# A change to a kernel

A Trainium2 kernel in raw Bass. Each change is traced through the code before it is run; then its result is given, and at the end why.

## The inputs

From the reference program:

~~~python
D_MODEL = 2048
BATCH = 1
SEQ = 256
DEPTH = 1
GLA_W = 3 * D_MODEL // 8
MLSTM_W = 3 * D_MODEL // 8
SGU_W = D_MODEL - GLA_W - MLSTM_W
GLA_HEADS = 4
GLA_DV = GLA_W // GLA_HEADS
GLA_DK = GLA_DV // 2
GLA_GATE_RANK = 16
GLA_GATE_TAU = 16.0
MLSTM_HEADS = 4
MLSTM_DV = MLSTM_W // MLSTM_HEADS
MLSTM_DK = MLSTM_DV // 2
CONV_WIDTH = 4
SGU_GROUPS = 4
SGU_CH = SGU_W // SGU_GROUPS
SGU_BLOCK = 128
REC_CHUNK = 64
D_FF = -(-8 * D_MODEL // 768) * 256
EPS = 1e-6
kernel_name = "hymba_style_gla_mlstm_gmlp_hybrid"
_drawn_inputs = setup_inputs
def setup_inputs(seed: int = 0) -> dict:
    key = jax.random.key(seed)
    ks = jax.random.split(key, 20)
    L, D = DEPTH, D_MODEL
    nrm = lambda k, shape, scale: jax.random.normal(k, shape, jnp.float32) * scale
    p = sum(_proj_sizes())
    gk = GLA_HEADS * GLA_DK
    mk = MLSTM_HEADS * MLSTM_DK
    return {
        "x": nrm(ks[0], (BATCH, SEQ, D), 1.0),
        "norm_mix": 1.0 + nrm(ks[1], (L, D), 0.1),
        "w_in": nrm(ks[2], (L, D, p), D ** -0.5),
        "gla_a2": nrm(ks[3], (L, GLA_GATE_RANK, gk), GLA_GATE_RANK ** -0.5),
        "gla_ab": nrm(ks[4], (L, gk), 0.1),
        "gla_norm": 1.0 + nrm(ks[5], (L, GLA_W), 0.1),
        "ml_conv": nrm(ks[6], (L, CONV_WIDTH, 2 * mk), CONV_WIDTH ** -0.5),
        "ml_ib": nrm(ks[7], (L, MLSTM_HEADS), 0.1),
        "ml_fb": 3.0 + 3.0 * jax.random.uniform(ks[8], (L, MLSTM_HEADS), jnp.float32),
        "ml_norm": 1.0 + nrm(ks[9], (L, MLSTM_W), 0.1),
        "sgu_ln_g": 1.0 + nrm(ks[10], (L, SGU_W), 0.1),
        "sgu_ln_b": nrm(ks[11], (L, SGU_W), 0.1),
        "sgu_w": nrm(ks[12], (L, SGU_GROUPS, SGU_BLOCK, SGU_BLOCK), SGU_BLOCK ** -0.5),
        "sgu_b": 1.0 + nrm(ks[13], (L, SGU_GROUPS, SGU_BLOCK), 0.1),
        "w_out": nrm(ks[14], (L, D, D), D ** -0.5),
        "norm_ffn": 1.0 + nrm(ks[15], (L, D), 0.1),
        "w_gu": nrm(ks[16], (L, D, 2 * D_FF), D ** -0.5),
        "w_down": nrm(ks[17], (L, D_FF, D), D_FF ** -0.5),
        "norm_final": 1.0 + nrm(ks[18], (D,), 0.1),
    }
def setup_inputs(seed=0):
    import zlib
    import numpy as np
    out = dict(_drawn_inputs(seed))
    spreads = {}
    factors = {'gla_ab': 3.929, 'ml_ib': 64.0, 'sgu_ln_b': 2.737}
    for name, (base, spread) in spreads.items():
        noise = np.random.default_rng([zlib.crc32(name.encode()), seed]).standard_normal(out[name].shape)
        drawn = base * np.exp(spread * noise) if base else spread * noise
        out[name] = __import__('jax').numpy.asarray(drawn.astype(out[name].dtype))
    for name, factor in factors.items():
        out[name] = (out[name] * factor).astype(out[name].dtype)
    return out
~~~

## The kernel

This version passes the check below. Parts that the changes do not touch are left out, as marked.

~~~python
from contextlib import ExitStack
import concourse.bass as bass
from concourse import mybir
F32 = mybir.dt.float32
F32R = mybir.dt.float32r
I8 = mybir.dt.int8
ALU = mybir.AluOpType
ACT = mybir.ActivationFunctionType
AX_X = mybir.AxisListType.X
P = 128
D = 2048
T = 256
NB = T // P
# ... lines 14 to 20 left out
FF = 5632
EPS = 1e-6
KC = D // P
FC = FF // P
GW = 512
UC = 2
R = 4
# ... lines 28 to 32 left out
IN_GROUPS = [(GQ, GW, 0), (GW, GW, GW), (2048, 272, 2048), (1024, GW, 1024), (1536, GW, 1536),
# ... lines 34 to 36 left out
UPG = KC // UC
UPD = FC // UC
NG_IN, NG_OUT, NG_FF, NG_DN = len(IN_GROUPS), D // GW, FF // GW, D // GW
# ... lines 40 to 50 stand in the diff
AT_IF, AT_RAW, AT_AM, AT_MB = 66, 74, 78, 87
CONV_AT = [79, 84, 88, 93]
# ... lines 53 to 59 stand in the diff
LAST = 3
OUT_ORDER = [(n, k) for n in (0, 1) for k in MIX_A + MIX_C] + [(n, k) for n in (0, 1) for k in MIX_B] \
    + [(n, k) for n in (2, 3) for k in range(UPG)]
OUT_DONE = [U_OUT + max(i for i, (m, _k) in enumerate(OUT_ORDER) if m == n) + 1 for n in range(NG_OUT)]
SUMMED = 9
def down_order():
    out, q, v = [], U_DN, V_DN
    odd = [1, 3, 5, 7, 9, 11, 13, 15, 17, 19]
    for half in range(2):
        lead = odd[:2] if half == 0 else []
        between = odd[len(lead):len(lead) + SUMMED - 1]
        rest = sorted(set(range(UPD)) - set(range(0, 2 * SUMMED, 2)) - set(lead) - set(between))
        groups = [("pair", k) for k in lead]
        for i in range(SUMMED):
            groups.append(("seven", 2 * i))
            if i < SUMMED - 1:
                groups.append(("pair", between[i]))
        alone = (2, LAST)[half]
        groups += [("pair", k) for k in rest[:-alone]]
        groups += [("left", k) for k in rest[-alone:]] + [("right", k) for k in rest[-alone:]]
        for kind, k in groups:
# ... lines 81 to 86 left out
for _kind, _half, _k, _q, _v in DOWN:
    SLOT_OF[_q] = _v
    if _kind in ("pair", "seven"):
# ... lines 90 to 96 left out
def hybrid_layer(nc, x, norm_mix, w_in, gla_a2, gla_ab, gla_norm, ml_conv, ml_ib, ml_fb, ml_norm,
                 sgu_ln_g, sgu_ln_b, sgu_w, sgu_b, w_out, norm_ffn, w_gu, w_down, norm_final, out):
    ctx = ExitStack()
    with ctx:
# ... lines 101 to 103 left out
        def sem(name):
            if name not in sems:
                sems[name] = ctx.enter_context(nc.semaphore(name))
            return sems[name]
# ... lines 108 to 127 left out
        raw = sb("raw", [P, R, UC * GW], align=1024)
        w_hi = sb("w_hi", [P, R, UC * GW], F32R)
        w_lo = sb("w_lo", [P, R, UC * GW], F32R)
        wide = ExitStack()
        hT_hi = sb("hT_hi", [P, KC, T], F32R, wide)
        hT_lo = sb("hT_lo", [P, KC, T], F32R, wide)
# ... lines 134 to 138 left out
        x1 = sb("x1", [P, NB, D], where=resid)
        resid.close()
        ff_sum = sb("ff_sum", [P, 2, UC, GW])
        ff_hi = sb("ff_hi", [P, UC, 4, P], F32R)
        ff_lo = sb("ff_lo", [P, UC, 4, P], F32R)
# ... lines 144 to 164 left out
        actT_hi = sb("actT_hi", [P, FC, T], F32R, late, align=1024)
        actT_lo = sb("actT_lo", [P, FC, T], F32R, late, align=1024)
# ... lines 167 to 173 left out
        actT_lo32 = sb("actT_lo32", [P, FC, T], F32, plain, align=1024)
# ... lines 175 to 192 left out
        def a21(t, g0, g1):
            return t[:, 0:4 * SUMMED, :].rearrange("p (g c) t -> p g c t", c=4)[:, g0:g1, 0, P:2 * P]
        def summands(g0, g1):
# ... lines 196 to 201 stand in the diff
            return tok[:, b, GV:GV + GW]
        mraw = gwork[:, 0:2 * H * PAD].rearrange("p (g t) -> p g t", g=2 * H)
        cumf = cum[:, :, :].rearrange("p h t -> p (h t)")
        qTf = qT[:, :, :].rearrange("p h t -> p (h t)")
        kTf = kT[:, :, :].rearrange("p h t -> p (h t)")
        acc = ctx.enter_context(nc.psum_tensor("acc", [P, 4, GW], F32))
        mx = ctx.enter_context(nc.psum_tensor("mx", [P, 4, GW], F32))
        loaded = [sem(f"w_loaded{s}") for s in range(R)]
        hi_ready, lo_ready, unit_used = sem("w_hi_ready"), sem("w_lo_ready"), sem("unit_used")
        def weights(w, row0, c0, width):
            return w[row0:row0 + UC * P, bass.ds(c0, width)].rearrange("(k p) n -> p k n", p=P)
        block = ctx.enter_context(nc.Block())
        @block.sync
        def _(sp):
            def load(w, u, slot, row0, c0, width, first=False):
                if not first:
                    sp.wait_ge(lo_ready, u - R + 1)
                sp.dma_start(raw[:, slot, 0:UC * width].rearrange("p (k n) -> p k n", k=UC),
                             weights(w, row0, c0, width)).then_inc(loaded[slot], 16)
            def load_x(b, part):
                c0, width = X_PARTS[part]
                sp.dma_start(xin[:, b, c0:c0 + width],
                             x[b * P:(b + 1) * P, c0:c0 + width]).then_inc(sem(f"x_loaded{b}{part}"), 16)
            load_x(0, 0)
            sp.dma_start(rowsN[:, :], norm_mix.rearrange("(c p) -> c p", p=P)).then_inc(sem("norm_loaded"), 16)
            for u in range(U_OUT):
# ... lines 228 to 230 left out
                c0, width, _at = IN_GROUPS[u // UPG]
                if u == 0:
                    sp.dma_start(raw[:, 0, 0:GW], w_in[0:P, 0:GW]).then_inc(sem("w_first_upper"), 16)
                    sp.dma_start(raw[:, 0, GW:2 * GW], w_in[P:2 * P, 0:GW]).then_inc(loaded[0], 16)
                else:
                    load(w_in, u, u % R, (u % UPG) * UC * P, c0, width, first=u < R)
            u = U_OUT
            for n, k in OUT_ORDER:
                load(w_out, u, u % R, k * UC * P, n * GW, GW)
                u += 1
# ... lines 241 to 251 stand in the diff
                    else:
                        load_ff(j, k, i, kind == "up")
            def load_down(n, k, q):
                sp.wait_ge(lo_ready, SLOT_OF.get(q - R, V_DN + q - R - U_DN) + 1)
                sp.dma_start(raw[:, q % R, :].rearrange("p (k n) -> p k n", k=UC),
                             weights(w_down, k * UC * P, n * GW, GW)).then_inc(loaded[q % R], 16)
            for kind, half, k, q, _v in DOWN:
                if kind in ("pair", "seven"):
# ... lines 260 to 263 left out
            def store(b, q):
                sp.dma_start(out[b * P:(b + 1) * P, q * GW:(q + 1) * GW],
                             x1[:, b, q * GW:(q + 1) * GW]).then_inc(sem("y_stored"), 16)
            for q in range(2):
                sp.wait_ge(sem("y0_by_dve"), q + 1)
                store(0, q)
            for q in range(2):
                sp.wait_ge(sem("y0_by_act"), q + 1)
                store(0, 2 + q)
            sp.wait_ge(sem("y1_by_dve"), 1)
            store(1, 0)
            sp.wait_ge(sem("y1_by_act"), 1)
            store(1, 2)
            sp.wait_ge(sem("y1_by_dve"), 2)
            store(1, 1)
            sp.wait_ge(sem("y_stored"), 16 * 4 * NB)
        @block.gpsimd
        def _(pool):
# ... lines 282 to 343 left out
            rsqrt_mean(rs_h, ms_h, tot_h, D, EPS, sem("rs_h_ready"))
            pool.wait_ge(sem("residual_added"), 2 * NG_OUT)
            for b in range(NB):
                pool.dma_start(x1_kept[b * P:(b + 1) * P, :], x1[:, b, :]).then_inc(sem("x1_stored"), 16)
            pool.wait_ge(unit_used, V_DN)
            pool.wait_ge(sem("gate_used"), 2 * NG_FF)
            pool.wait_ge(sem("x1_stored"), 16 * NB)
            for b in range(NB):
                pool.dma_start(x1[:, b, :], x1_kept[b * P:(b + 1) * P, :]).then_inc(sem("x1_back"), 16)
            pool.dma_start(nf_row[:, :], norm_final.partition_broadcast(P)).then_inc(sem("nf_loaded"), 16)
            for b in range(NB):
                pool.wait_ge(sem("ms_f_ready"), b + 1)
# ... lines 356 to 358 left out
        def _(act):
            act.dma_start(xin[:, 1, 0:X_PARTS[0][1]], x[P:2 * P, 0:X_PARTS[0][1]]).then_inc(sem("x_loaded10"), 16)
            act.wait_ge(sem("ident_ready"), 1)
            act.activation(stat[:, 88:89], ident[:, 0:1], ACT.Copy).then_inc(sem("table_warm"), 1)
            def high(u, slot, width, uses, fresh=False):
                act.wait_ge(loaded[slot], uses)
                if not fresh:
                    act.wait_ge(unit_used, u - R + 1)
                act.activation(w_hi[:, slot, 0:UC * width], raw[:, slot, 0:UC * width], ACT.Copy)\
                   .then_inc(hi_ready, 1)
            def transposed_high(bank, c, dst, scale, done):
                for i in range(2):
                    act.activation(dst[:, c + i, :], mx[:, bank, i * T:(i + 1) * T], ACT.Copy, scale=scale(c + i))\
# ... lines 372 to 375 left out
            def evacuate(g):
                _c0, width, at = IN_GROUPS[g]
                act.wait_ge(unit_used, (g + 1) * UPG)
# ... lines 379 to 412 left out
            for b in range(KC // 2):
                act.wait_ge(sem("xT_psum"), b + 1)
                transposed_high(b % 4, 2 * b, hT_hi, lambda c: cols[:, c:c + 1], sem("hT_hi_ready"))
                if b == 0:
                    act.wait_ge(sem("w_first_upper"), 16)
                    act.activation(w_hi[:, 0, 0:GW], raw[:, 0, 0:GW], ACT.Copy).then_inc(sem("w_first_hi"), 1)
# ... lines 419 to 422 left out
            for u in range(UPG, U_FF):
# ... lines 424 to 461 left out
                if u == AT_RAW + 4:
                    act.wait_ge(sem("ml_raw_psum"), 1)
                    act.wait_ge(sem("ml_pad"), 1)
                    act.activation(mraw[:, 0:H, 3:3 + T], mx[0:DK, 0:2, :].rearrange("p k (h t) -> p (k h) t", t=T),
                                   ACT.Copy).then_inc(sem("ml_q_raw"), 1)
# ... lines 467 to 498 left out
                if u == AT_O_B + 3:
                    act.wait_ge(sem("ml_o"), 1)
                    act.activation(den.rearrange("p (k h) -> p k h", h=2), mx[:, :, 2 * DV:2 * DV + 2], ACT.Copy)\
# ... lines 502 to 511 left out
            def gate_silu(used, gates_read=None):
                act.wait_ge(unit_used, used)
                if gates_read is not None:
                    act.wait_ge(sem("act_ready"), gates_read)
# ... lines 516 to 525 stand in the diff
                    if k == 3:
                        out_squares(NG_OUT - 1)
                    if k == 6:
                        out_high(NG_OUT - 1)
                    if k == 11:
                        act.wait_ge(sem("rs_h_ready"), 1)
                        gate_silu(U_FF + UPG)
# ... lines 533 to 552 stand in the diff
                        ff_high(j, i + 1, v + 1, GW)
# ... lines 554 to 566 stand in the diff
                               accum_out=ss_f[:, b * NG_DN + n:b * NG_DN + n + 1]).then_inc(sem("f_squared"), 1)
                act.wait_ge(sem("f_squared"), 2 * n + b + 1)
            def down_squares(n):
                for b in range(NB):
                    down_square(n, b)
            def down_high(v, q, c0=0):
                act.wait_ge(loaded[q % R], 16 * (q // R + 1))
                act.wait_ge(unit_used, v - R + 1)
                act.activation(w_hi[:, v % R, c0:UC * GW], raw[:, q % R, c0:UC * GW], ACT.Copy).then_inc(hi_ready, 1)
            def sum_high(v, src, made):
                act.wait_ge(sem("w_sums"), made)
                act.wait_ge(unit_used, v - R + 1)
                act.activation(w_hi[:, v % R, :], src[:, :, :].rearrange("p k n -> p (k n)"), ACT.Copy).then_inc(hi_ready, 1)
            def summand_high(g0, g1):
                act.wait_ge(unit_used, V_DN)
                act.wait_ge(sem("act_lo"), NG_FF - 1)
                for hi, _lo, s in summands(g0, g1):
                    act.activation(hi, s, ACT.Copy).then_inc(sem("s_hi_ready"), 1)
# ... lines 585 to 602 left out
            def scaled(b, q, done):
                y = x1[:, b, q * GW:(q + 1) * GW]
                act.activation(y, y, ACT.Copy, scale=rs_f[:, b:b + 1]).then_inc(done, 1)
# ... lines 606 to 617 left out
        def _(dve):
            chain = [0]
            def step(ins):
                chain[0] += 1
                ins.then_inc(sem("dve_chain"), 1)
            def settle():
                dve.wait_ge(sem("dve_chain"), chain[0])
            def low(u, slot, width):
                dve.wait_ge(hi_ready, u + 1)
                dve.tensor_tensor(w_lo[:, slot, 0:UC * width], raw[:, slot, 0:UC * width],
                                  w_hi[:, slot, 0:UC * width].bitcast(F32), ALU.subtract).then_inc(lo_ready, 1)
# ... lines 629 to 708 left out
            for u in range(UPG, U_FF):
# ... lines 710 to 792 left out
                if u in CONV_AT:
# ... lines 794 to 798 left out
                    for tap in range(1, 4):
                        for c, dst in pair:
                            dve.wait_ge(sem("dve_chain"), chain[0] - 1 if tap < 3 or c % 2 == 0 else chain[0])
                            w = cols96[:, H + 8 * tap + c:H + 8 * tap + c + 1]
                            ins = dve.scalar_tensor_tensor(out=dst, in0=mraw[:, c, tap:tap + T], scalar=w, in1=dst,
# ... lines 804 to 825 left out
                for at, buf, col, name in ((AT_V, gl_v, 0, "v"), (AT_U, gl_u, MQ, "u")):
                    for b in range(NB):
# ... lines 828 to 833 left out
                        if u == at + 4 + b:
                            dve.wait_ge(sem(f"gelu_tanh_{name}"), b + 1)
                            ins = dve.scalar_tensor_tensor(out=src, in0=buf(b), scalar=1.0, in1=src,
# ... lines 837 to 916 left out
            def activate_folded(groups, used):
                for b in range(NB):
                    if b == 0:
                        dve.wait_ge(sem("up_block0"), groups)
                        dve.wait_ge(sem("up_folded"), groups * 2)
                    else:
                        dve.wait_ge(unit_used, used)
                    dve.tensor_tensor(up_part(b), acc[:, 2 + b, :], up_part(b), ALU.add).then_inc(sem("up_whole"), 1)
                    if b == 0:
                        dve.wait_ge(sem("gate_used"), groups * 2 + 2)
                        dve.wait_ge(sem("actT_psum"), groups)
                    dve.wait_ge(sem("up_whole"), groups * 2 + (b - 1))
                    dve.scalar_tensor_tensor(out=act_tok[:, b, :], in0=up_part(b), scalar=rs_h[:, b:b + 1],
                                             in1=gate_s[:, b, :], op0=ALU.mult, op1=ALU.mult)\
                       .then_inc(sem("act_ready"), 1)
            def activate(used, gates_done):
                dve.wait_ge(unit_used, used)
                dve.wait_ge(sem("gate_used"), gates_done)
                for b in range(NB):
# ... lines 936 to 961 stand in the diff
                dve.wait_ge(sem("x1T_psum"), NG_OUT)
                dve.wait_ge(sem("h2T_lo_ready"), KC)
                full = ff_sum[:, 0, :, :].rearrange("p k n -> p (k n)")
                tiles = full.rearrange("p (k c b n) -> p k c b n", k=UC, c=2, b=NB)
                a11, a21_, a12_, a22_ = (tiles[:, :, c, b, :] for c in range(2) for b in range(NB))
                s1, s3, s2, s4 = (ff_sum[:, 1, :, :].rearrange("p k (s n) -> p k s n", s=4)[:, :, i, :] for i in range(4))
                step(dve.tensor_tensor(full, hT_hi[:, 0:4, :].rearrange("p c t -> p (c t)").bitcast(F32),
                                       hT_lo[:, 0:4, :].rearrange("p c t -> p (c t)").bitcast(F32), ALU.add))
                settle()
                dve.tensor_tensor(s1, a21_, a22_, ALU.add).then_inc(sem("ff_sums_made"), 1)
                dve.tensor_tensor(s3, a11, a21_, ALU.subtract).then_inc(sem("ff_sums_made"), 1)
                dve.wait_ge(sem("ff_sums_made"), 1)
# ... lines 974 to 984 stand in the diff
                    low(U_FF + k, k % R, GW)
                    if k == 3:
                        out_add(NG_OUT - 1)
# ... lines 988 to 990 left out
                        dve.tensor_reduce(out=tot_h, in_=ss_h.rearrange("p (b n) -> p b n", b=NB), axis=AX_X,
                                          op=ALU.add).then_inc(sem("tot_h_ready"), 1)
                    if k == 11:
# ... lines 994 to 1045 stand in the diff
                        ff_sum_low(j, 0, v + 2)
                        ff_sum_low(j, 1, v + 3)
                    if kind == "gate" and k == 4:
# ... lines 1049 to 1069 stand in the diff
                else:
                    dve.wait_ge(unit_used, used)
                dst = x1[:, b, n * GW:(n + 1) * GW]
                dve.tensor_tensor(dst, acc[:, 2 * (n % 2) + b, :], dst, ALU.add).then_inc(sem("residual_added"), 1)
# ... lines 1074 to 1079 left out
            def down_low(v, q, c0=0):
                dve.wait_ge(hi_ready, v + 1)
                dve.tensor_tensor(w_lo[:, v % R, c0:UC * GW], raw[:, q % R, c0:UC * GW],
                                  w_hi[:, v % R, c0:UC * GW].bitcast(F32), ALU.subtract).then_inc(lo_ready, 1)
            def sum_low(v, src):
                dve.wait_ge(hi_ready, v + 1)
                dve.tensor_tensor(w_lo[:, v % R, :], src[:, :, :].rearrange("p k n -> p (k n)"),
                                  w_hi[:, v % R, :].bitcast(F32), ALU.subtract).then_inc(lo_ready, 1)
            def weight_sums(q, made, earlier):
                a = q % R
                if earlier is None:
                    dve.wait_ge(sem("act_ready"), 2 * NG_FF)
                else:
                    dve.wait_ge(lo_ready, earlier + 4)
                dve.wait_ge(loaded[a], 16 * (q // R + 1))
                dve.wait_ge(loaded[a + 1], 16 * (q // R + 1))
                dve.tensor_tensor(gate_s[:, :, :], raw[:, a + 1, :].rearrange("p (k n) -> p k n", k=UC),
                                  raw[:, a:a + 2, 0:GW], ALU.subtract).then_inc(sem("w_sums"), 1)
                dve.wait_ge(sem("actT_psum"), NG_FF)
                dve.wait_ge(sem("w_sums"), made - 1)
# ... lines 1100 to 1103 left out
            def summand_low(batch):
                for i, (hi, lo, s) in enumerate(summands(*SPLIT[batch])):
                    dve.wait_ge(sem("s_hi_ready"), 3 * batch + i + 1)
                    dve.tensor_tensor(lo, s, hi.bitcast(F32), ALU.subtract).then_inc(sem("s_lo_ready"), 1)
# ... lines 1108 to 1110 left out
            def fold_banks(half, used):
                p1, p5, p6, p7 = (mx[:, i, :] for i in range(4))
                x, t6, t7 = folded_parts(half)
                dve.wait_ge(unit_used, used)
                dve.wait_ge(sem("x1_back"), 16 * NB)
# ... lines 1116 to 1186 left out
        def _(pe):
# ... lines 1188 to 1203 left out
            def opening_unit(u):
                slot, tbs = u % R, [slice(b * P, (b + 1) * P) for b in range(NB)]
# ... lines 1206 to 1428 left out
            def act_transposed(ready, banks_read=None):
                pe.wait_ge(sem("act_ready"), ready)
                if banks_read is not None:
                    pe.wait_ge(sem("act_lo"), banks_read)
                for i in range(4):
                    for b in range(NB):
                        ins = transpose(mx[:, i // 2, (i % 2) * T + b * P:(i % 2) * T + (b + 1) * P],
                                        act_tok[:, b, i * P:(i + 1) * P], P)
                ins.then_inc(sem("actT_psum"), 1)
            def first_gate_up():
                for k in range(2 * UPG):
                    if k == 0:
                        pe.wait_ge(sem("residual_added"), 2 * (NG_OUT - 1))
                    if k == UPG:
                        pe.wait_ge(sem("residual_added"), 2 * NG_OUT)
                    if k < UPG:
                        pe.wait_ge(sem("h2T_lo_ready"), UC * (k + 1))
                    unit(U_FF + k, k % R, GW, hT_hi, hT_lo, UC * (k % UPG), 2 * (k // UPG), k % UPG == 0, k % UPG == UPG - 1)
                    if k == 2:
                        x1_transposed(NG_OUT - 1)
            def ff_product(o, a, w, first, last):
                pe.matmul(o, a[0], w[0], start=first, stop=False)
                pe.matmul(o, a[0], w[1], start=False, stop=False)
# ... lines 1452 to 1482 stand in the diff
                ins.then_inc(unit_used, 1)
# ... lines 1484 to 1502 stand in the diff
                opened.add((half, bank))
                o = (acc if bank < 4 else mx)[:, bank % 4, :]
                pe.matmul(o, a[0], w[0], start=first, stop=False)
                pe.matmul(o, a[0], w[1], start=False, stop=False)
                return pe.matmul(o, a[1], w[0], start=False, stop=last)
            def down_unit(v, k, half, right, last):
                pe.wait_ge(lo_ready, v + 1)
                for b in range(NB):
                    for i in range(UC):
                        a = [t[:, UC * k + i, b * P:(b + 1) * P] for t in (actT_hi, actT_lo)]
                        w = [t[:, v % R, i * GW:(i + 1) * GW] for t in (w_hi, w_lo)]
                        ins = product(2 * right + b, a, w, half, last and i == UC - 1)
                ins.then_inc(unit_used, 1)
            def down_seven(v, k, half, last, first):
                g = k // 2
                s1, s3 = ((s_hi[:, g, i, :], s_lo[:, g, i, :]) for i in range(2))
                s2, s4 = ((s_hi[:, g, 2 + i, :], t[:, 4 * g, P:2 * P]) for i, t in enumerate((actT_hi, actT_lo)))
                a11, a12_, a22_ = ((actT_hi[:, c, tb], actT_lo[:, c, tb])
# ... lines 1521 to 1523 left out
                pe.wait_ge(lo_ready, v + 1)
                if first:
                    pe.wait_ge(sem("act_lo"), NG_FF)
# ... lines 1527 to 1532 left out
                product(0, a12_, w(v, 1), half, False).then_inc(unit_used, 1)
                pe.wait_ge(lo_ready, v + 2)
                if first and half == 1:
                    pe.wait_ge(sem("residual_added"), 2 * NG_OUT + 3)
                product(2, s4, w(v + 1, 1), half, False).then_inc(unit_used, 1)
                pe.wait_ge(lo_ready, v + 3)
                product(5, s1, w(v + 2, 0), half, last)
                product(7, s3, w(v + 2, 1), half, last).then_inc(unit_used, 1)
                pe.wait_ge(lo_ready, v + 4)
                product(6, s2, w(v + 3, 0), half, last)
                product(1, a22_, w(v + 3, 1), half, False).then_inc(unit_used, 1)
            pe.wait_ge(sem("act_lo"), NG_FF - 1)
            pe.wait_ge(sem("gate_used"), 2 * NG_FF)
            for i, (kind, half, k, q, v) in enumerate(DOWN):
# ... lines 1547 to 1549 left out
                if kind in ("pair", "left"):
                    if half == 0 and k >= UPD - 2:
                        pe.wait_ge(sem("act_lo"), NG_FF)
                    down_unit(v, k, half, 0, final)
                if kind == "pair":
                    if i == 0:
                        pe.wait_ge(sem("act_ready"), 2 * NG_FF)
# ... lines 1557 to 1591 left out
~~~

## The check

Each version is built for the chip and then run in the instruction-level simulator with its race detector on. The run must end, and the outputs must be finite and agree with the reference within bounds. A version can fail by a data race, a semaphore race, a deadlock, NaN or inf, wrong values, a read of memory that it has not written, or a refusal by the build. The simulator fills memory that was never written with NaN and refuses most reads of bytes that still belong to an earlier tile.

## Change 1, to the kernel above

~~~diff
--- before.py
+++ after.py
@@ -40,11 +40,22 @@
 U_OUT = NG_IN * UPG
 U_FF = U_OUT + NG_OUT * UPG
 U_DN = U_FF + NG_FF * 2 * UPG
-FF_ORDER = [("gate", 2, 0, 0), ("gate", 3, 1, 1), ("gate", 4, 2, 2), ("gate", 5, 3, 3), ("seven", 0, 4, 4),
-            ("gate", 6, 6, 8), ("gate", 7, 7, 9), ("seven", 1, 8, 10)] + [("up", k, 8 + k, 12 + k) for k in range(2, UPG)]
-FF_SLOTS = 20
+FF_SUMMED = 3
+FF_ORDER = [("gate", 3, 0, 0), ("gate", 4, 1, 1), ("gate", 5, 4, 2), ("seven", 0, 2, 3), ("gate", 6, 5, 7), ("gate", 7, 8, 8),
+            ("seven", 1, 6, 9), ("up", 3, 9, 13), ("seven", 2, 10, 14)] + [("up", k, 8 + k, 14 + k) for k in range(4, UPG)]
+FF_SLOTS = 22
 FF_BASE = U_FF + 2 * UPG - FF_SLOTS
-FF_SLOT_OF = [-4, -3, -2, -1] + [v + d for kind, _k, _i, v in FF_ORDER for d in ((0, 1) if kind == "seven" else (0,))]
+SEVEN_END = {k: v + 4 for kind, k, _i, v in FF_ORDER if kind == "seven"}
+FF_SLOT_OF = {i - R: i - R for i in range(R)}
+for _kind, _k, _i, _v in FF_ORDER:
+    FF_SLOT_OF[_i] = _v
+    if _kind == "seven":
+        FF_SLOT_OF[_i + 1] = _v + 1
+def lin(j, m, c=0):
+    p, o = j
+    return o * m + c if p is None else p * (2 * m) + (o * m + c)
+def ring(j, v):
+    return (v + 2 * ((j[1] - 1) % 2)) % R
 V_DN = FF_BASE + FF_SLOTS * NG_FF
 MIX_A, MIX_C, MIX_B = [0, 1, 2], [6, 7], [3, 4, 5]
 LEVEL_AT, AT_O_A, AT_OT_A = 38, 70, 82
@@ -53,7 +64,7 @@
 AT_V, AT_U, AT_LN, AT_MIXED, AT_OT_C = 76, 87, (83, 85), 88, 93
 AT_TANH, AT_SC, AT_O_B, AT_OT_B, AT_MO = 95, 96, 99, 103, 100
 MIXED_A, MIXED_C, MIXED_B = 6, 10, 16
-WARM, WARM_X, WARM_W = 5, 1, 2
+WARM, WARM_X, WARM_W = 5, 1, 4
 X_PARTS = [(0, 256), (256, 256), (512, 512), (1024, 512), (1536, 512)]
 X_AHEAD = {1: (1,), 2: (2,), 4: (3, 4)}
 X_AT = {0: 0, 1: 1, 2: 2, 4: 3, 6: 4}
@@ -196,6 +207,7 @@
             return ((s_hi[:, g0:g1, 0:2, :], s_lo[:, g0:g1, :, :], s_32[:, g0:g1, :, :]),
                     (s_hi[:, g0:g1, 2, :], a21(actT_hi, g0, g1), a21(actT_hi32, g0, g1)),
                     (s_hi[:, g0:g1, 3, :], a21(actT_lo, g0, g1), a21(actT_lo32, g0, g1)))
+        third_hi, third_lo, third_32 = (t[:, FC - 4:FC - 2, :] for t in (actT_hi, actT_lo, actT_lo32))
         def gl_u(b):
             return tok[:, b, GG:GG + GW]
         def gl_v(b):
@@ -241,11 +253,11 @@
             for k in range(2 * UPG):
                 load(w_gu, U_FF + k, k % R, (k % UPG) * UC * P, FF if k >= UPG else 0, GW)
             def load_ff(j, k, i, up):
-                sp.wait_ge(lo_ready, j * FF_SLOTS + (FF_BASE + FF_SLOT_OF[i] + 1))
+                sp.wait_ge(lo_ready, j * FF_SLOTS + (FF_BASE + FF_SLOT_OF[i - R] + 1))
                 sp.dma_start(raw[:, i % R, :].rearrange("p (k n) -> p k n", k=UC),
                              weights(w_gu, k * UC * P, j * GW + (FF if up else 0), GW)).then_inc(loaded[i % R], 16)
             for j in range(1, NG_FF):
-                for kind, k, i, _v in FF_ORDER:
+                for kind, k, i, _v in sorted(FF_ORDER, key=lambda entry: entry[2]):
                     if kind == "seven":
                         load_ff(j, k, i, False)
                         load_ff(j, k, i + 1, True)
@@ -516,10 +528,13 @@
                 for b in range(NB):
                     act.activation(gate_s[:, b, :], acc[:, b, :], ACT.Silu, scale=rs_h[:, b:b + 1])\
                        .then_inc(sem("gate_used"), 1)
-            def act_high(groups, c):
+            def act_high(groups, c, kept=None):
                 act.wait_ge(sem("actT_psum"), groups)
                 act.activation(actT_hi[:, bass.ds(c, 4), :].rearrange("p c t -> p (c t)"),
                                mx[:, 0:2, :].rearrange("p k n -> p (k n)"), ACT.Copy).then_inc(sem("act_hi"), 1)
+                if kept is not None:
+                    act.activation(actT_lo32[:, bass.ds(kept, 1), P:2 * P].rearrange("p c t -> p (c t)"), mx[:, 0, P:2 * P],
+                                   ACT.Copy).then_inc(sem("a21_kept"), 1)
             def first_gate_up():
                 for k in range(2 * UPG):
                     high(U_FF + k, k % R, GW, 16 * ((U_FF + k) // R + 1))
@@ -533,20 +548,23 @@
                 act.wait_ge(sem("ff_sums_made"), 4)
                 act.activation(ff_hi[:, :, :, :].rearrange("p k s n -> p (k s n)"),
                                ff_sum[:, 1, :, :].rearrange("p k n -> p (k n)"), ACT.Copy).then_inc(sem("ff_hi_ready"), 1)
+                act.wait_ge(sem("ff_sums_made"), 8)
+                act.activation(third_hi.rearrange("p c t -> p (c t)"), third_32.rearrange("p c t -> p (c t)"), ACT.Copy)\
+                   .then_inc(sem("ff_hi_ready"), 1)
             def ff_high(j, i, v, c0=0):
-                act.wait_ge(loaded[i % R], j * (16 * 2 * UPG // R) + 16 * ((U_FF + i) // R + 1))
-                act.wait_ge(unit_used, j * FF_SLOTS + (FF_BASE + v - R + 1))
-                act.activation(w_hi[:, v % R, c0:UC * GW], raw[:, i % R, c0:UC * GW], ACT.Copy).then_inc(hi_ready, 1)
+                act.wait_ge(loaded[i % R], lin(j, 16 * 2 * UPG // R, 16 * ((U_FF + i) // R + 1)))
+                act.wait_ge(unit_used, lin(j, FF_SLOTS, FF_BASE + v - R + 1))
+                act.activation(w_hi[:, ring(j, v), c0:UC * GW], raw[:, i % R, c0:UC * GW], ACT.Copy).then_inc(hi_ready, 1)
             def ff_sum_high(j, d, v, made):
-                act.wait_ge(sem("ff_w_sums"), j * 4 + (made - 4))
-                act.wait_ge(unit_used, j * FF_SLOTS + (FF_BASE + v - R + 1))
-                act.activation(w_hi[:, v % R, :], ff_sum[:, d, :, :].rearrange("p k n -> p (k n)"), ACT.Copy)\
+                act.wait_ge(sem("ff_w_sums"), lin(j, 2 * FF_SUMMED, made - 2 * FF_SUMMED))
+                act.wait_ge(unit_used, lin(j, FF_SLOTS, FF_BASE + v - R + 1))
+                act.activation(w_hi[:, ring(j, v), :], ff_sum[:, d, :, :].rearrange("p k n -> p (k n)"), ACT.Copy)\
                    .then_inc(hi_ready, 1)
-            def gate_up(j):
+            def gate_up(j, summed=True):
                 for kind, k, i, v in FF_ORDER:
-                    if kind == "up" and k == 4:
-                        act.wait_ge(unit_used, j * FF_SLOTS + (FF_BASE + 12))
-                        act.wait_ge(lo_ready, j * FF_SLOTS + (FF_BASE + 13))
+                    if kind == "up" and k == 7:
+                        act.wait_ge(unit_used, lin(j, FF_SLOTS, FF_BASE + SEVEN_END[2]))
+                        act.wait_ge(lo_ready, lin(j, FF_SLOTS, FF_BASE + SEVEN_END[2]))
                         act.activation(ff_sum[:, 0, 0, :], mx[:, 2, :], ACT.Copy).then_inc(sem("p1_kept"), 1)
                     ff_high(j, i, v)
                     if kind == "seven":
@@ -554,13 +572,15 @@
                         ff_sum_high(j, 0, v + 2, 2 * k + 1)
                         ff_sum_high(j, 1, v + 3, 2 * k + 2)
                     if kind == "gate" and k == 5:
-                        act_high(j, j * 4 - 4)
-                    if kind == "up" and k == 6:
-                        act.wait_ge(sem("gate_folded"), j * 2)
-                        gate_silu(j * FF_SLOTS + (FF_BASE + 14), j * 2)
+                        act_high(lin(j, 1), lin(j, 4, -4), lin(j, 4, -4) if summed else None)
+                act.wait_ge(sem("gate_folded"), lin(j, 2))
+                gate_silu(lin(j, FF_SLOTS, FF_BASE + SEVEN_END[2]), lin(j, 2))
             first_gate_up()
-            with act.Fori(1, NG_FF) as j:
-                gate_up(j)
+            gate_up((None, 1))
+            with act.Fori(1, NG_FF // 2) as p:
+                gate_up((p, 0))
+                gate_up((p, 1))
+            gate_up((None, NG_FF - 1), summed=False)
             def down_square(n, b):
                 act.wait_ge(sem("residual_added"), 2 * NG_OUT + 2 * n + b + 1)
                 act.activation(junk_f[:, 0:GW], x1[:, b, n * GW:(n + 1) * GW], ACT.Square,
@@ -936,26 +956,33 @@
                     dve.scalar_tensor_tensor(out=act_tok[:, b, :], in0=acc[:, 2 + b, :], scalar=rs_h[:, b:b + 1],
                                              in1=gate_s[:, b, :], op0=ALU.mult, op1=ALU.mult)\
                        .then_inc(sem("act_ready"), 1)
-            def act_low(groups, c, summed=False):
+            def act_low(groups, c):
                 dve.wait_ge(sem("act_hi"), groups)
                 d = bass.ds(c, 4)
                 dve.tensor_tensor(actT_lo[:, d, :].rearrange("p c t -> p (c t)"), mx[:, 0:2, :].rearrange("p k n -> p (k n)"),
                                   actT_hi[:, d, :].rearrange("p c t -> p (c t)").bitcast(F32), ALU.subtract)\
-                   .then_inc(sem("act_lo_made" if summed else "act_lo"), 1)
+                   .then_inc(sem("act_lo"), 1)
             def act_sums(j, g):
-                a11, a12_, a21_, a22_ = (mx[:, 0, c * P:(c + 1) * P] for c in (0, 2, 1, 3))
+                dve.wait_ge(sem("act_hi"), lin(j, 1))
+                dve.wait_ge(sem("a21_kept"), lin(j, 1))
+                d = bass.ds(lin(j, 4, -3), 3)
+                dve.tensor_tensor(actT_lo[:, d, :].rearrange("p c t -> p (c t)"),
+                                  mx[:, 0:2, :].rearrange("p k n -> p (k n)")[:, T:4 * T],
+                                  actT_hi[:, d, :].rearrange("p c t -> p (c t)").bitcast(F32), ALU.subtract)\
+                   .then_inc(sem("act_lo_made"), 1)
+                c = bass.ds(lin(j, 4, -4), 1)
+                dve.tensor_tensor(actT_lo[:, c, 0:P].rearrange("p c t -> p (c t)"), mx[:, 0, 0:P],
+                                  actT_hi[:, c, 0:P].rearrange("p c t -> p (c t)").bitcast(F32), ALU.subtract)\
+                   .then_inc(sem("act_lo_made"), 1)
+                a11, a12_, a22_ = (mx[:, 0, c * P:(c + 1) * P] for c in (0, 2, 3))
                 s1, s3 = (s_32[:, g, i, :].rearrange("p g n -> p (g n)") for i in range(2))
-                c = bass.ds(j * 4 - 4, 1)
                 s2, s4 = (t[:, c, P:2 * P].rearrange("p c t -> p (c t)") for t in (actT_hi32, actT_lo32))
-                dve.wait_ge(sem("act_lo_made"), j)
-                dve.tensor_copy(s4, a21_).then_inc(sem("a21_kept"), 1)
-                dve.wait_ge(sem("a21_kept"), j)
                 dve.tensor_tensor(s1, a22_, s4, ALU.add).then_inc(sem("s1_made"), 1)
                 dve.tensor_tensor(s3, a11, s4, ALU.subtract).then_inc(sem("s3_made"), 1)
-                dve.wait_ge(sem("s1_made"), j)
+                dve.wait_ge(sem("s1_made"), lin(j, 1))
                 dve.scalar_tensor_tensor(out=s2, in0=a11, scalar=-1.0, in1=s1, op0=ALU.mult, op1=ALU.add).then_inc(sem("s2_made"), 1)
-                dve.wait_ge(sem("s2_made"), j)
-                dve.wait_ge(sem("s3_made"), j)
+                dve.wait_ge(sem("s2_made"), lin(j, 1))
+                dve.wait_ge(sem("s3_made"), lin(j, 1))
                 dve.tensor_tensor(s4, a12_, s2, ALU.subtract).then_inc(sem("act_lo"), 1)
             def ff_summands():
                 dve.wait_ge(sem("x1_stored"), 16 * NB)
@@ -974,11 +1001,29 @@
                 dve.tensor_tensor(s2, s1, a11, ALU.subtract).then_inc(sem("ff_sums_made"), 1)
                 dve.wait_ge(sem("ff_sums_made"), 3)
                 dve.tensor_tensor(s4, a12_, s2, ALU.subtract).then_inc(sem("ff_sums_made"), 1)
+            def third_summands():
+                full = actT_lo32[:, FC - 2:FC, :]
+                a11, a21_, a12_, a22_ = (full[:, c, b * P:(b + 1) * P] for c in range(2) for b in range(NB))
+                s1, s3, s2, s4 = (third_32[:, i // 2, (i % 2) * P:(i % 2 + 1) * P] for i in range(4))
+                step(dve.tensor_tensor(full.rearrange("p c t -> p (c t)"),
+                                       hT_hi[:, 4:6, :].rearrange("p c t -> p (c t)").bitcast(F32),
+                                       hT_lo[:, 4:6, :].rearrange("p c t -> p (c t)").bitcast(F32), ALU.add))
+                settle()
+                dve.tensor_tensor(s1, a21_, a22_, ALU.add).then_inc(sem("ff_sums_made"), 1)
+                dve.tensor_tensor(s3, a11, a21_, ALU.subtract).then_inc(sem("ff_sums_made"), 1)
+                dve.wait_ge(sem("ff_sums_made"), 5)
+                dve.tensor_tensor(s2, s1, a11, ALU.subtract).then_inc(sem("ff_sums_made"), 1)
+                dve.wait_ge(sem("ff_sums_made"), 7)
+                dve.tensor_tensor(s4, a12_, s2, ALU.subtract).then_inc(sem("ff_sums_made"), 1)
             def ff_summands_low():
                 dve.wait_ge(sem("ff_hi_ready"), 1)
                 flat = ff_hi[:, :, :, :].rearrange("p k s n -> p (k s n)").bitcast(F32)
                 dve.tensor_tensor(ff_lo[:, :, :, :].rearrange("p k s n -> p (k s n)"),
                                   ff_sum[:, 1, :, :].rearrange("p k n -> p (k n)"), flat, ALU.subtract)\
+                   .then_inc(sem("ff_lo_ready"), 1)
+                dve.wait_ge(sem("ff_hi_ready"), 2)
+                dve.tensor_tensor(third_lo.rearrange("p c t -> p (c t)"), third_32.rearrange("p c t -> p (c t)"),
+                                  third_hi.rearrange("p c t -> p (c t)").bitcast(F32), ALU.subtract)\
                    .then_inc(sem("ff_lo_ready"), 1)
             def first_gate_up():
                 for k in range(2 * UPG):
@@ -994,52 +1039,59 @@
                         dve.wait_ge(sem("rs_h_ready"), 1)
                     if k == 13:
                         ff_summands()
+                        third_summands()
                 ff_summands_low()
             def ff_low(j, i, v, c0=0):
-                dve.wait_ge(hi_ready, j * FF_SLOTS + (FF_BASE + v + 1))
-                dve.tensor_tensor(w_lo[:, v % R, c0:UC * GW], raw[:, i % R, c0:UC * GW],
-                                  w_hi[:, v % R, c0:UC * GW].bitcast(F32), ALU.subtract).then_inc(lo_ready, 1)
+                dve.wait_ge(hi_ready, lin(j, FF_SLOTS, FF_BASE + v + 1))
+                dve.tensor_tensor(w_lo[:, ring(j, v), c0:UC * GW], raw[:, i % R, c0:UC * GW],
+                                  w_hi[:, ring(j, v), c0:UC * GW].bitcast(F32), ALU.subtract).then_inc(lo_ready, 1)
             def ff_sum_low(j, d, v):
-                dve.wait_ge(hi_ready, j * FF_SLOTS + (FF_BASE + v + 1))
-                dve.tensor_tensor(w_lo[:, v % R, :], ff_sum[:, d, :, :].rearrange("p k n -> p (k n)"),
-                                  w_hi[:, v % R, :].bitcast(F32), ALU.subtract).then_inc(lo_ready, 1)
+                dve.wait_ge(hi_ready, lin(j, FF_SLOTS, FF_BASE + v + 1))
+                dve.tensor_tensor(w_lo[:, ring(j, v), :], ff_sum[:, d, :, :].rearrange("p k n -> p (k n)"),
+                                  w_hi[:, ring(j, v), :].bitcast(F32), ALU.subtract).then_inc(lo_ready, 1)
             def ff_weight_sums(j, i, k, opening=False):
                 a = i % R
                 for slot in range(2):
-                    dve.wait_ge(loaded[a + slot], j * (16 * 2 * UPG // R) + 16 * ((U_FF + i) // R + 1))
-                if k == 1:
-                    dve.wait_ge(lo_ready, j * FF_SLOTS + (FF_BASE + 8))
+                    dve.wait_ge(loaded[a + slot], lin(j, 16 * 2 * UPG // R, 16 * ((U_FF + i) // R + 1)))
+                if k > 0:
+                    dve.wait_ge(lo_ready, lin(j, FF_SLOTS, FF_BASE + SEVEN_END[k - 1]))
                 elif opening:
-                    dve.wait_ge(sem("ff_lo_ready"), 1)
+                    dve.wait_ge(sem("ff_lo_ready"), 2)
                 else:
-                    dve.wait_ge(sem("gate_folded"), j * 2 - 2)
-                    dve.wait_ge(sem("up_folded"), j * 2 - 2)
+                    dve.wait_ge(sem("gate_folded"), lin(j, 2, -2))
+                    dve.wait_ge(sem("up_folded"), lin(j, 2, -2))
                 dve.tensor_tensor(ff_sum[:, 0, :, :], raw[:, a + 1, :].rearrange("p (k n) -> p k n", k=UC),
                                   raw[:, a:a + 2, 0:GW], ALU.subtract).then_inc(sem("ff_w_sums"), 1)
-                dve.wait_ge(sem("ff_w_sums"), j * 4 + (2 * k - 3))
+                dve.wait_ge(sem("ff_w_sums"), lin(j, 2 * FF_SUMMED, 2 * (k - FF_SUMMED) + 1))
                 dve.tensor_tensor(ff_sum[:, 1, 0, :], raw[:, a + 1, GW:2 * GW], ff_sum[:, 0, 0, :], ALU.subtract)\
                    .then_inc(sem("ff_t2"), 1)
-                dve.wait_ge(sem("ff_t2"), j * 2 + (k - 1))
+                dve.wait_ge(sem("ff_t2"), lin(j, FF_SUMMED, k - FF_SUMMED + 1))
                 dve.tensor_tensor(ff_sum[:, 1, 1, :], raw[:, a, GW:2 * GW], ff_sum[:, 1, 0, :], ALU.subtract)\
                    .then_inc(sem("ff_w_sums"), 1)
             p1, t6, t7 = (ff_sum[:, i // 2, i % 2, :] for i in range(3))
             def fold_gate(j):
-                dve.wait_ge(unit_used, j * FF_SLOTS + (FF_BASE + 14))
-                dve.wait_ge(sem("p1_kept"), j)
+                dve.wait_ge(unit_used, lin(j, FF_SLOTS, FF_BASE + SEVEN_END[2]))
+                dve.wait_ge(sem("p1_kept"), lin(j, 1))
                 dve.tensor_tensor(t6, mx[:, 3, :], p1, ALU.add).then_inc(sem("t6_made"), 1)
                 dve.tensor_tensor(acc[:, 0, :], acc[:, 0, :], p1, ALU.add).then_inc(sem("gate_folded"), 1)
-                dve.wait_ge(sem("t6_made"), j)
+                dve.wait_ge(sem("t6_made"), lin(j, 1))
                 dve.tensor_tensor(t7, mx[:, 1, :], t6, ALU.add).then_inc(sem("t7_made"), 1)
-                dve.wait_ge(sem("t7_made"), j)
+                dve.wait_ge(sem("t7_made"), lin(j, 1))
                 dve.tensor_tensor(acc[:, 1, :], acc[:, 1, :], t7, ALU.add).then_inc(sem("gate_folded"), 1)
             def fold_up(j):
-                dve.wait_ge(sem("act_ready"), j * 2)
+                dve.wait_ge(sem("act_ready"), lin(j, 2))
                 dve.tensor_tensor(up_part(0), mx[:, 0, :], t6, ALU.add).then_inc(sem("up_folded"), 1)
                 dve.tensor_tensor(up_part(1), mx[:, 0, :], t7, ALU.add).then_inc(sem("up_folded"), 1)
             def gate_up(j, opening=False, summed=True):
                 for kind, k, i, v in FF_ORDER:
                     if kind == "seven":
                         ff_weight_sums(j, i, k, opening)
+                        if k == 0 and summed:
+                            act_sums(j, bass.ds(lin(j, 1, -1), 1))
+                        elif k == 0:
+                            act_low(lin(j, 1), lin(j, 4, -4))
+                    if kind == "up" and k == 6:
+                        fold_gate(j)
                     ff_low(j, i, v)
                     if kind == "seven":
                         ff_low(j, i + 1, v + 1, GW)
@@ -1049,21 +1101,15 @@
                         if opening:
                             activate(FF_SLOTS + FF_BASE, 2)
                         else:
-                            activate_folded(j - 1, j * FF_SLOTS + FF_BASE)
-                    if kind == "gate" and k == 5:
-                        act_low(j, j * 4 - 4, summed)
-                        if summed:
-                            act_sums(j, bass.ds(j - 1, 1))
-                    if kind == "up":
-                        if k == 5:
-                            fold_gate(j)
-                        if k == 6:
-                            fold_up(j)
+                            activate_folded(lin(j, 1, -1), lin(j, FF_SLOTS, FF_BASE))
+                    if kind == "up" and k == 7:
+                        fold_up(j)
             first_gate_up()
-            gate_up(1, True)
-            with dve.Fori(2, SUMMED + 1) as j:
-                gate_up(j)
-            gate_up(SUMMED + 1, summed=False)
+            gate_up((None, 1), True)
+            with dve.Fori(1, NG_FF // 2) as p:
+                gate_up((p, 0))
+                gate_up((p, 1))
+            gate_up((None, NG_FF - 1), summed=False)
             def down_add(n, b, used):
                 if n == NG_DN - 1 and b == 0:
                     dve.wait_ge(sem("last_block0"), 1)
@@ -1452,31 +1498,35 @@
                 return pe.matmul(o, a[1], w[0], start=False, stop=last)
             def ff_seven(j, k, v):
                 def w(d, i):
-                    return tuple(t[:, (v + d) % R, i * GW:(i + 1) * GW] for t in (w_hi, w_lo))
-                s1, s3, s2, s4 = ((ff_hi[:, k, i, :], ff_lo[:, k, i, :]) for i in range(4))
+                    return tuple(t[:, ring(j, v + d), i * GW:(i + 1) * GW] for t in (w_hi, w_lo))
+                if k < 2:
+                    s1, s3, s2, s4 = ((ff_hi[:, k, i, :], ff_lo[:, k, i, :]) for i in range(4))
+                else:
+                    s1, s3, s2, s4 = (tuple(t[:, i // 2, (i % 2) * P:(i % 2 + 1) * P] for t in (third_hi, third_lo))
+                                      for i in range(4))
                 a11, a12_, a22_ = ((hT_hi[:, c, tb], hT_lo[:, c, tb])
                                    for c, tb in ((2 * k, slice(0, P)), (2 * k + 1, slice(0, P)), (2 * k + 1, slice(P, 2 * P))))
-                first, last = k == 0, k == 1
-                pe.wait_ge(lo_ready, j * FF_SLOTS + (FF_BASE + v + 1))
+                first, last = k == 0, k == FF_SUMMED - 1
+                pe.wait_ge(lo_ready, lin(j, FF_SLOTS, FF_BASE + v + 1))
                 ff_product(mx[:, 2, :], a11, w(0, 0), first, last)
                 ff_product(acc[:, 0, :], a12_, w(0, 1), False, last).then_inc(unit_used, 1)
-                pe.wait_ge(lo_ready, j * FF_SLOTS + (FF_BASE + v + 2))
+                pe.wait_ge(lo_ready, lin(j, FF_SLOTS, FF_BASE + v + 2))
                 ff_product(acc[:, 2, :], s4, w(1, 1), first, False).then_inc(unit_used, 1)
-                pe.wait_ge(lo_ready, j * FF_SLOTS + (FF_BASE + v + 3))
+                pe.wait_ge(lo_ready, lin(j, FF_SLOTS, FF_BASE + v + 3))
                 if k == 0:
-                    pe.wait_ge(sem("act_lo"), j)
+                    pe.wait_ge(sem("act_lo"), lin(j, 1))
                 ff_product(mx[:, 0, :], s1, w(2, 0), first, last)
                 ff_product(mx[:, 1, :], s3, w(2, 1), first, last).then_inc(unit_used, 1)
-                pe.wait_ge(lo_ready, j * FF_SLOTS + (FF_BASE + v + 4))
+                pe.wait_ge(lo_ready, lin(j, FF_SLOTS, FF_BASE + v + 4))
                 ff_product(mx[:, 3, :], s2, w(3, 0), first, last)
                 ff_product(acc[:, 1, :], a22_, w(3, 1), False, last).then_inc(unit_used, 1)
             def ff_unit(j, k, v, up):
-                pe.wait_ge(lo_ready, j * FF_SLOTS + (FF_BASE + v + 1))
+                pe.wait_ge(lo_ready, lin(j, FF_SLOTS, FF_BASE + v + 1))
                 for b in range(NB):
                     for c in range(UC):
                         a = [t[:, UC * k + c, b * P:(b + 1) * P] for t in (hT_hi, hT_lo)]
-                        w = [t[:, v % R, c * GW:(c + 1) * GW] for t in (w_hi, w_lo)]
-                        ins = ff_product(acc[:, 2 * up + b, :], a, w, (not up or b == 1) and k == 2 and c == 0,
+                        w = [t[:, ring(j, v), c * GW:(c + 1) * GW] for t in (w_hi, w_lo)]
+                        ins = ff_product(acc[:, 2 * up + b, :], a, w, (not up or b == 1) and k == FF_SUMMED and c == 0,
                                          up and k == UPG - 1 and c == UC - 1)
                     if up and k == UPG - 1 and b == 0:
                         ins.then_inc(sem("up_block0"), 1)
@@ -1484,19 +1534,21 @@
             def gate_up(j, opening=False):
                 for kind, k, _i, v in FF_ORDER:
                     if v == 0:
-                        pe.wait_ge(sem("gate_used"), j * 2)
+                        pe.wait_ge(sem("gate_used"), lin(j, 2))
                     if kind == "seven":
                         if opening and k == 0:
-                            pe.wait_ge(sem("ff_lo_ready"), 1)
+                            pe.wait_ge(sem("ff_lo_ready"), 2)
                         ff_seven(j, k, v)
                     else:
                         ff_unit(j, k, v, kind == "up")
                     if v == 0:
-                        act_transposed(j * 2, None if opening else j - 1)
+                        act_transposed(lin(j, 2), None if opening else lin(j, 1, -1))
             first_gate_up()
-            gate_up(1, True)
-            with pe.Fori(2, NG_FF) as j:
-                gate_up(j)
+            gate_up((None, 1), True)
+            with pe.Fori(1, NG_FF // 2) as p:
+                gate_up((p, 0))
+                gate_up((p, 1))
+            gate_up((None, NG_FF - 1))
             opened = set()
             def product(bank, a, w, half, last):
                 first = (half, bank) not in opened
~~~

### Trace

1. Hunks in order.
 - Constants: three summed pairs, `FF_SLOTS` 20→22, a new `FF_ORDER`, `SEVEN_END`, a keyed `FF_SLOT_OF`, `lin`, `ring`; `WARM_W` 2→4.
 - Views: `third_hi/lo/32` on chunks 40–41 of `actT_*`.
 - SP: loads sorted by `i`.
 - ACT: `act_high` keeps a21; `ff_hi_ready` reaches 2; p1 copy moves before up 7; `gate_silu` moves after the loop.
 - DVE: `act_sums` absorbs the split subtraction; `third_summands`; `fold_gate` moves before `ff_low` of up 6; `fold_up` moves after `ff_low` of up 7.
 - PE: third seven, `ring` slots. All `Fori` loops handle two groups per trip.

2. Ring and trips. `U_FF` is a multiple of 4 and `FF_BASE = U_FF - 6`. For j=1 the absolute index is U_FF+16+v, slot v%4; for j=2 it is 22 higher, slot (v+2)%4, as `ring` gives. `Fori(1, 5)` gives p=1..4, hence j=2..9; j=1 and j=10 stand outside, with ring offsets 0 and 2. `V_DN` = U_FF+236, again slot 0. The counts agree.

3. Raw slots. The i values are 0,1,4,2,3,5,8,6,7,9,10,11,12..15: all sixteen. Each seven has i%4 = 2, so `raw[:, a:a + 2]` is slots 2 and 3. Could the sorted loads deadlock? i=4 needs lo v0; i=6 needs v3; i=8 needs v2; i=9 needs v7; i=10 needs v9; i=12 needs v8; i=13 needs v13. v2 consumes i=4, loaded before i=6 blocks; v8 consumes i=8, loaded after i=6 and 7, which need only v3 and v4. No cycle. The next group's i=0..3 use -4..-1, the slots of up 4..7.

4. Semaphore counts. j=1, k=0: `ff_w_sums` waits 6-6+1=1, `ff_t2` waits 3-3+1=1, `ff_sum_high` waits 1 and 2. j=2, k=2: `ff_w_sums` waits 12-2+1=11, the fifth sum of the second six. The `ff_sum` rewrite for k>0 waits for lo up to `SEVEN_END[k-1]`, and those lows wait for ACT's highs. This closes.

5. PSUM groups. Gate banks `acc[0:2]` start at k==3, v=0, after `gate_used` 2j, and end in seven 2. `acc[2]` starts at seven 0's s4; `acc[3]` starts at up 3 with b==1. mx 0..3 start at k==0 and stop at k==2. Before mx 0 is written, PE waits `act_lo` ≥ j. The banks are consistent.

6. `act_sums`. Was the removed `act_lo_made` wait needed? It separated the full low subtraction from the copy into s4, which shares bytes. The new subtractions write chunks c+1..c+3 and columns 0:P of c; ACT writes columns P:2P. They are disjoint. s1 and s3 read s4 after `a21_kept`; s2 waits s1; s4 waits s2 and s3. Columns `T:4*T` of banks 0–1 are chunks 1..3, 768 elements, matching `d`. Each instruction has at most one PSUM input. The first subtractions precede s4 on VectorE's queue, which the Trainium skill's PSUM page calls strict FIFO; no completion guarantee is needed between these writes, since their bytes are disjoint.

7. Third summands. Chunk pair 4,5 matches 2k for k=2. s1 raises `ff_sums_made` to 5, s3 to 6, s2 to 7, s4 to 8; waits 5 and 7 fit; ACT waits 8; DVE's low waits `ff_hi_ready` 2; opening waits `ff_lo_ready` 2. Chunks 40–43 are not a product destination for j≤10 (last is 36–39). What those bytes overlapped earlier is in left-out lines.

8. Deadlock around the folds. DVE stops in `fold_gate` before low v20, waiting for `p1_kept`. ACT has issued high v20 (needs unit v16) and then waits unit 18 and lo 18, both available from v≤17. It copies p1; DVE goes on; ACT issues high v21. `gate_silu` follows `gate_folded`. No cycle.

9. Moved `fold_up`: who relied on its old position? It reads t6 and t7, that is `ff_sum[:, 0, 1, :]` and `ff_sum[:, 1, 0, :]`. `x1 = sb("x1", [P, NB, D], where=resid)`, then `resid.close()`, then `ff_sum` is allocated: the released place. `ff_summands` accordingly begins with `dve.wait_ge(sem("x1_stored"), 16 * NB)` before writing `ff_sum`, and gpsimd later reloads x1 from `x1_kept`. The sizes fit: ff_sum, ff_hi and ff_lo take 8+4+4 KiB per partition, x1 takes 16 KiB.

10. The reload is preceded by `pool.wait_ge(unit_used, V_DN)`, `gate_used` 2*NG_FF and `x1_stored`. In the old order, `fold_up` came after `ff_low` of up 6 and before `ff_low` of up 7; the last PE unit waited for that later lo, so `unit_used` V_DN followed `fold_up`. In the new order, for j=10, `ff_low` of up 7 increments lo first, and only then `if kind == "up" and k == 7: fold_up(j)` runs. PE may finish unit 21 and raise `unit_used` to V_DN without `fold_up`.

11. Does `gate_used` = 22 close it? ACT's `gate_silu` waits `gate_folded` 20 and `act_ready` 20. `gate_folded` comes from `fold_gate`, earlier than `fold_up`; `act_ready` 20 comes from early in group 10. `up_folded` is waited on only by DVE. So nothing orders the reads of t6 and t7 against `pool.dma_start(x1[:, b, :], ...)`, which writes those bytes. Timing usually favours the fold, as twelve matmuls and DMA start-up intervene, but no semaphore does. In earlier groups the next `ff_sum` write waits `up_folded`.

12. Remaining places. `activate_folded` waits `up_folded` and `gate_used` 2j, both matched. `summed` is false only for j=10, so nine sums are made, equal to `SUMMED`. The `WARM_W` use is left out.

13. Ranking: no value fault, cycle or count mismatch appears. The one opening is the last group's `fold_up` reads of `ff_sum` against the `x1_back` DMA writes. The exact addresses are in a left-out helper, though the waits and the release order show the sharing. The forecast is a data race reported there.

Verdict before the run: it fails with a data race (chance of passing: 23 in 100).

### Result

The version failed with a data race.

~~~text
RaceCondition: Single-core race (core 0)
WRITE(x1) without proper synchronization with prior op READ(ff_sum) which is DVE instruction #855, but this WRITE is only synchronized with DVE instructions through #854. The current op is SDMA packets on SWDGE queue 0 (qPoolDynamic) engines 0,1,2,3,4,5,6,7,8,9,10,11,12,13,14,15 (#16 on engine 0).
Prior Instruction I-3894 : DVE TensorTensor wait:S[act_ready]>=20 out=[dt.float32@up_s_set:[[1024, 128], [1, 512]]] in=[dt.float32@mx_set:[[2048, 128], [1, 512]], dt.float32@ff_sum_set+512:[[2048, 128], [1, 512]]] op=AluOpType.add  update:S[up_folded]++1
Current Instruction I-964 :  PL DMACopy wait:S[x1_stored]>=32 out=[dt.float32@x1_set:[[4096, 128], [1, 2048]]] in=[dt.float32@x1_kept_set:[[2048, 128], [1, 2048]]] queue=qPoolDynamic mode=Copy oob_is_err=True cce_op=AluOpType.bypass single_packet=False ant_dge_precooked=False  update:S[x1_back]+=16
~~~

## Trying a fix

Steps 10 and 11 found this: DVE #855, waiting `act_ready` 20, is group 10's first `fold_up` read of `ff_sum`; I-964 is the `x1_back` DMA, synchronized through #854. The reload needs `up_folded` 20, covering both reads, while `fold_up` keeps its new place.

~~~diff
--- before.py
+++ after.py
@@ -360,4 +360,5 @@
             pool.wait_ge(unit_used, V_DN)
             pool.wait_ge(sem("gate_used"), 2 * NG_FF)
+            pool.wait_ge(sem("up_folded"), 2 * (NG_FF - 1))
             pool.wait_ge(sem("x1_stored"), 16 * NB)
             for b in range(NB):
~~~

Groups 1 to 10 each raise `up_folded` by 2, so 20 is its final count and no uncounted increment follows. `fold_up` waits for nothing from the reload, so no cycle forms. Both reads of t6 and t7 then precede the DMA writes. The remaining risk is a second fault in the downstream part, hidden because the run stopped at this race; the printed counts show none. Chance of passing: 85 in 100.

The patched version passed the check.

The run confirms that waiting for both of group 10's folds closes the race and that no second fault stood behind it in the check; the patched version was not run on a chip. The patch cures the fault. The change stays whole, and the reload's possible overlap with those folds is given up. Moving `fold_up` back before `ff_low` of up 7 would also mend it, at the cost of that part of the change.

## Why change 1 failed

The rule, from code and message: a DMA may overwrite bytes that another engine's compute reads only after waiting on a signal that follows their last such read, directly or through another engine. Earlier, `fold_up` stood at `k == 6`, before `ff_low` of up 7, so `unit_used` covered it.

The Trainium skill's overview page calls unsynchronised concurrent access to the same memory a real hazard. A chip could therefore read overwritten t6 or t7, with timing alone against it (not run).

The trace in hindsight. The trace's forecast was right. Step 10 decided it, finding that the move takes `fold_up` out from under `unit_used`; step 11 ruled out `gate_used` as cover.

Steps 9 and 13 inferred the shared address from `where=resid` and the close, with the allocator left out; the message settles it by naming `x1` over `ff_sum`. Step 7's earlier use of chunks 40 to 43 and step 12's `WARM_W` rest on left-out lines; the patched version keeps both and passes.

To carry over. When a read moves later past the instruction whose semaphore increment covered it, check every wait guarding the next write to those bytes, especially in the last repetition (here group 10, which stands after the loop), where a DMA on another queue reuses the space.
